# Attention-recurrence layer with routed mixture of experts and gated per-layer input

A Trainium2 kernel in Tile, and a series of changes to it. Each change is traced through the code, then its result is given.

The kernel mixes attention and a recurrence, projects the result into `h`, routes 256 tokens to 32 experts, and applies a gated per-layer input. In the expert phase, PE's `gather` selects token columns with split `h` tiles from `prep`; Activation and DVE evacuate them into `xsT`, copy each expert's slots into `xs`, and PE's `stage1` multiplies them by streamed weights. The generator `finish` applies Silu, transposes and stores the hidden values, one segment per `step()` call through the deque `todo`. SP, PE, DVE and Activation follow code order under `manual_schedule`; Tile adds the semaphores and makes a tile's first write wait until an earlier tile of its tag has released a slot. A second phase runs the down projections, scatters them to tokens, and computes the gate.

## The inputs

The reference program's inputs, by name, type and shape:

~~~text
x: float32 [1, 256, 2048]
p: float32 [1, 1, 256, 256]
mix_norm: float32 [1, 2048]
w_in: float32 [1, 2048, 5128]
b_forget: float32 [1, 8]
q_norm: float32 [1, 128]
k_norm: float32 [1, 128]
conv_w: float32 [1, 4, 1024]
conv_b: float32 [1, 1024]
w_rec_gate: float32 [1, 8, 128, 128]
b_rec_gate: float32 [1, 1024]
w_in_gate: float32 [1, 8, 128, 128]
b_in_gate: float32 [1, 1024]
lru_lambda: float32 [1, 1024]
w_out: float32 [1, 2048, 2048]
ffn_norm: float32 [1, 2048]
w_router_group: float32 [1, 2048, 4]
w_router_expert: float32 [1, 2048, 32]
w_expert_gate: float32 [1, 32, 2048, 256]
w_expert_up: float32 [1, 32, 2048, 256]
w_expert_down: float32 [1, 32, 256, 2048]
ple_norm: float32 [1, 2048]
w_ple_gate: float32 [1, 2048, 2048]
w_ple_up: float32 [1, 256, 2048]
~~~

## The kernel

This version passes the check below. Parts that the changes do not touch are left out, as marked.

~~~python
from collections import deque
from contextlib import ExitStack
import concourse.bass as bass
import concourse.tile as tile
from concourse import bass_utils, mybir
from concourse.bass import ds, ts
from concourse.masks import make_identity
from concourse._compat import with_exitstack
F32 = mybir.dt.float32
F32R = mybir.dt.float32r
BF16 = mybir.dt.bfloat16
I32 = mybir.dt.int32
U32 = mybir.dt.uint32
AF = mybir.ActivationFunctionType
ALU = mybir.AluOpType
AX = mybir.AxisListType
PSUM = bass.MemoryType.PSUM
P = 128
S = 256
D = 2048
KT = D // P
NH = 8
DH = 128
NE = 32
CAP = 64
EPS = 1e-6
RING = 6
RING2 = 4
RING3 = 7
NEG = 1e30
WARM = 12
LIGHT = 32
HEAVY = 4
ROUNDS = tuple((128 * r, 64, (2 * r, 2 * r + 1)) for r in range(HEAVY // 2)) + tuple(
    (64 * HEAVY + 32 * (j - HEAVY), LIGHT, tuple(range(j, j + 4))) for j in range(HEAVY, NE, 4))
SLOTS = 128 * len(ROUNDS)
BLOCKS = ((0, 512), (512, 512), (1024, 512), (1536, 256), (1792, 256))
FIXED = 4
STAGE1 = tuple((CAP, (j, j + 1)) for j in range(0, FIXED + HEAVY, 2)) + tuple(
    (LIGHT, tuple(range(j, j + 4))) for j in range(FIXED + HEAVY, NE, 4))
EARLY = (((3, 0),), ((2, 1), (3, 1)))
# ... lines 42 to 55 left out
def hymba_layer_kernel(ctx, tc, x, xT, gains, w_in, w_f, rnn_v, w_gates, qk_g, b_f, w_out,
# ... lines 57 to 59 left out
    const = ctx.enter_context(tc.tile_pool(name="const", bufs=1))
    ring = ctx.enter_context(tc.tile_pool(name="ring", bufs=RING))
    psum1 = ExitStack()
    acc = psum1.enter_context(tc.tile_pool(name="acc", bufs=4, space=PSUM))
    tps = psum1.enter_context(tc.tile_pool(name="tps", bufs=4, space=PSUM))
    slots = deque([ring] * RING)
    def slot():
        pool = slots.popleft()
        slots.append(pool)
        return pool.tile([P, 2048], F32, tag="w", name="wchunk")
    def chunk(src):
        t = slot()[:, :src.shape[1]]
        nc.sync.dma_start(t, src)
        return t
    def bank(pool, tag):
        return pool.tile([P, 512], F32, tag=tag, name=tag)
    gain_sb = const.tile([P, 3, KT], F32, name="gain_sb")
    nc.scalar.dma_start(gain_sb, gains)
    rnnv = const.tile([P, 8, 8], F32, name="rnnv")
    nc.scalar.dma_start(rnnv, rnn_v)
    qkg = const.tile([P, 2], F32, name="qkg")
    nc.scalar.dma_start(qkg, qk_g)
    bf_sb = const.tile([96, 1], F32, name="bf_sb")
    nc.scalar.dma_start(bf_sb, b_f)
    h = const.tile([P, 2, D], F32, name="h")
# ... lines 85 to 87 left out
    prep = ctx.enter_context(tc.tile_pool(name="prep", bufs=4, side="right"))
    rx_pool = phase1.enter_context(tc.tile_pool(name="mixp", bufs=1, side="right"))
    xstack = ExitStack()
    xpool = xstack.enter_context(tc.tile_pool(name="xpool", bufs=1))
    w1 = ExitStack()
    wk = w1.enter_context(tc.tile_pool(name="wk", bufs=1, side="right"))
    xh = [xpool.tile([P, 4, S], F32R, name=f"xh{c}") for c in range(4)]
    xl = [xpool.tile([P, 4, S], F32R, name=f"xl{c}") for c in range(4)]
# ... lines 96 to 111 left out
    def X(kt):
        return xh[kt // 4][:, kt % 4, :], xl[kt // 4][:, kt % 4, :]
    mh = rx_pool.tile([P, KT, S], F32R, name="mh")
    ml = rx_pool.tile([P, KT, S], F32R, name="ml")
    ident = const.tile([P, P], F32, name="ident")
    make_identity(nc, ident)
    ones = const.tile([P, P], F32, name="ones")
    nc.vector.memset(ones, 1.0)
    copied = const.tile([P, 1], F32, name="copied")
# ... lines 121 to 125 left out
    tri = const.tile([P, P], F32, name="tri")
    nc.gpsimd.memset(tri, 0.0)
    nc.gpsimd.affine_select(tri, tri, [[-1, P]], ALU.is_ge, NEG, base=0, channel_multiplier=1)
    mhalf = const.tile([P, 16], F32, name="mhalf")
    nc.gpsimd.memset(mhalf, -0.5)
    wg = wk.tile([P, 2, 8, P], F32, name="wg")
    def rsqrt_mean(dst, src, n, cnt):
        nc.gpsimd.tensor_scalar(dst, src, 1.0 / cnt, EPS, ALU.mult, ALU.add)
        nc.gpsimd.tensor_tensor(dst, dst, mhalf[:, :n], ALU.pow)
    WB = 12
    rstd = const.tile([P, 2], F32, name="rstd")
    rbc = wk.tile([P, S], F32, name="rbc")
    def load_x():
        for tb in range(2):
            nc.sync.dma_start(h[:, tb, :], x[tb * P:(tb + 1) * P, :])
        ss = wk.tile([P, 2], F32, name="ss")
        for tb in range(2):
            junk = wk.tile([P, D], BF16, tag="v", name="junk", bufs=2)
# ... lines 144 to 146 left out
        for tb in range(2):
            dg = wk.tile([P, P], F32, tag="w2", name="dg", bufs=WB)
# ... lines 149 to 151 left out
    def split_unit(raw):
        uh = prep.tile([P, 512], F32R, tag="uh", name="uh")
        ul = prep.tile([P, 512], F32R, tag="ul", name="ul")
        with tc.high_priority():
            nc.scalar.activation(uh, raw, AF.Copy)
            nc.vector.tensor_tensor(ul, raw, uh.bitcast(F32), ALU.subtract)
        return uh, ul
# ... lines 159 to 197 left out
    sp8 = wk.tile([P, 2, 8], F32, name="sp8")
    def rnn_const():
        lam = rnnv[:, 7, :]
        e = wk.tile([P, 8], F32, name="sp_e")
        nc.scalar.activation(e, lam, AF.Abs)
        nc.scalar.activation(e, e, AF.Exp, scale=-1.0)
        l1 = wk.tile([P, 8], F32, name="sp_l")
        log1p_exp_neg(nc, lambda nm: wk.tile([P, 8], F32, name=nm), l1, e)
        m = wk.tile([P, 8], F32, name="sp_m")
        nc.vector.tensor_scalar(m, lam, -1.0, 0.0, ALU.mult, ALU.max)
        nc.vector.tensor_tensor(m, m, l1, ALU.add)
        nc.vector.tensor_scalar(sp8[:, 0, :], m, 8.0, None, ALU.mult)
        nc.vector.tensor_scalar(sp8[:, 1, :], m, -8.0, None, ALU.mult)
    def w2(nm):
        return wk.tile([P, 2, S], F32, tag="w2", name=nm, bufs=WB)
    def rnn_half(n0, px, pg):
        rb = rbc[:, None, :].to_broadcast([P, 2, S])
        zs, ys = [], []
        for j in range(2):
            rxp = wk.tile([P, 2, S + 4], F32, tag="rxp", name="rxp", bufs=2)
# ... lines 218 to 271 left out
    cT = wk.tile([P, 2, NH], F32, name="cT")
    c3 = wk.tile([96, S], BF16, name="c3")
    sel = wk.tile([96, NH, P], BF16, name="sel")
    def forget():
        wfr = wk.tile([P, KT, NH], F32, tag="w2", name="wfr", bufs=WB)
        nc.scalar.dma_start(wfr, w_f)
        wf = wk.tile([P, KT, 2, NH], F32R, tag="w2", name="wf", bufs=WB)
        nc.scalar.activation(wf[:, :, 0, :], wfr, AF.Copy)
        nc.vector.tensor_tensor(wf[:, :, 1, :], wfr, wf[:, :, 0, :].bitcast(F32), ALU.subtract)
        fold8 = wk.tile([16, NH], F32, name="fold8")
        nc.vector.tensor_tensor(fold8, ident[0:16, 0:NH], ident[0:16, NH:16], ALU.add)
        sel8 = wk.tile([96, NH], F32, name="sel8")
# ... lines 284 to 290 left out
        fs = wk.tile([16, S], F32, tag="w2", name="fs", bufs=WB)
        nc.vector.tensor_tensor(fs, ps[0:16, :S], rbc[0:16, :], ALU.mult)
        fw = wk.tile([16, 12, NH], F32, tag="w2", name="fw", bufs=WB)
# ... lines 294 to 297 left out
        z, e, l1, c_sb = [wk.tile([96, S], F32, tag="w2", name=nm, bufs=WB) for nm in ("fz", "fe", "fl", "c_sb")]
# ... lines 299 to 301 left out
        log1p_exp_neg(nc, lambda nm: wk.tile([96, S], F32, tag="w2", name=nm, bufs=WB), l1, e)
# ... lines 303 to 316 left out
    gqk = wk.tile([P, 1], F32, name="gqk")
    def normed(ps, nm):
        ss = wk.tile([P, 2, 4], F32, tag="qss", name="qss", bufs=2)
        for tb in range(2):
            for hh in range(4):
                jk = wk.tile([P, P], BF16, tag="jk", name="jk", bufs=2)
                nc.scalar.activation(jk, ps[tb][:, hh * P:(hh + 1) * P], AF.Square, scale=rstd[:, tb:tb + 1],
                                     accum_out=ss[:, tb, hh:hh + 1])
        sc = wk.tile([P, 2, 4], F32, tag="qsc", name="qsc", bufs=2)
# ... lines 326 to 328 left out
        for hh in range(4):
            o = wk.tile([P, 2, P], F32, tag="qkn", name=nm, bufs=8)
# ... lines 331 to 334 left out
    def evac_v(ps):
        v = wk.tile([P, 2, 512], F32, tag="v", name="v", bufs=2)
        for tb in range(2):
            nc.scalar.activation(v[:, tb, :], ps[tb], AF.Copy, scale=rstd[:, tb:tb + 1])
        return v
    def attention(hd, qn, kn, v):
# ... lines 341 to 346 left out
        qkT = wk.tile([P, 4, P], F32, tag="qkT", name="qkT", bufs=2)
# ... lines 348 to 351 left out
        csm = wk.tile([P, 3, P], F32, tag="csm", name="csm", bufs=2)
# ... lines 353 to 359 left out
        pr = wk.tile([P, 3, P], F32, tag="pr", name="pr", bufs=2)
# ... lines 361 to 363 left out
        mx = wk.tile([P, 6], F32, tag="mx", name="mx", bufs=2)
# ... lines 365 to 374 left out
        pT = wk.tile([P, 3 * P], F32, tag="pT", name="pT", bufs=2)
# ... lines 376 to 415 left out
    def w_out_evac(nh, ps):
        for n in range(2):
            for tb in range(2):
                hs = h[:, tb, (2 * nh + n) * 512:(2 * nh + n + 1) * 512]
                nc.vector.tensor_tensor(hs, hs, ps[2 * tb + n], ALU.add)
    xstack.close()
    const2 = ctx.enter_context(tc.tile_pool(name="const2", bufs=1, reuse_waits="tile"))
    rank_bc = const2.tile([P, 2, NE], F32, name="rank_bc")
    row0 = const2.tile([P, NE], F32, name="row0")
    offi = const2.tile([P, FIXED], I32, name="offi")
    ku = const2.tile([P, NE], F32, name="ku")
    place = const2.tile([P, 3, NE], I32, name="place")
    sorted_id = const2.tile([P, NE], I32, name="sorted_id")
    slot_id = const2.tile([P, len(ROUNDS)], F32, name="slot_id")
    dest = const2.tile([P, 2, 2, 2], F32, name="dest")
    ids = const2.tile([P, NE], I32, name="ids")
    starts = const2.tile([P, NE], I32, name="starts")
    wr = const2.tile([P, 2, 2, 2], F32, name="wr")
    scat8 = const2.tile([P, S], F32R, name="scat8")
    sort_t = tri.rearrange("p (a e) -> p a e", a=4)
    cap_t = rnnv.rearrange("p a b -> p (a b)").rearrange("p (a e) -> p a e", a=2)
    overn = const2.tile([P, 1], I32, name="overn")
    off = const2.tile([P, NE], F32, name="off")
    iota = const2.tile([P, P], F32, name="iota")
    pos01 = const2.tile([P, 2, 2], F32, name="pos01")
    ring2 = ctx.enter_context(tc.tile_pool(name="ring2", bufs=RING2, reuse_waits="tile"))
# ... lines 442 to 448 left out
    ring3 = r3.enter_context(tc.tile_pool(name="ring3", bufs=RING3, reuse_waits="tile"))
    slots.extend([ring3] * RING3)
    rt = phase1.enter_context(tc.tile_pool(name="rt", bufs=1, side="right", reuse_waits="tile"))
    wrt = rt.tile([P, KT, 36], F32, name="wrt")
# ... lines 453 to 456 left out
    grp = rt.tile([P, 4, 8], F32, name="grp")
    nc.gpsimd.iota(grp, [[1, 4], [0, 8]], base=0, channel_multiplier=0, allow_small_or_imprecise_dtypes=True)
    lower = rt.tile([P, P], BF16, name="lower")
    nc.gpsimd.memset(lower, 1.0)
    nc.gpsimd.affine_select(lower, lower, [[1, P]], ALU.is_gt, 0.0, base=0, channel_multiplier=-1)
    ones_bf = rt.tile([P, P], BF16, name="ones_bf")
    nc.gpsimd.memset(ones_bf, 1.0)
    fold = rt.tile([P, 36], F32, name="fold")
    nc.vector.tensor_tensor(fold, ident[:, 0:36], ident[:, 64:100], ALU.add)
    lgs = rt.tile([P, S], F32, name="lgs")
    nc.gpsimd.memset(lgs, 0.0)
    ss2 = rt.tile([P, 2, 4], F32, name="ss2")
    w_out_steps(0, ps0, range(8))
    w_out_evac(0, ps0)
    def router_chunk(n, lg):
        hT = rt.tile([P, 4, S], F32, tag="hT", name="hT", bufs=2)
# ... lines 473 to 489 left out
        for tb in range(2):
            jk = rt.tile([P, 512], BF16, tag="rjk", name="rjk", bufs=2)
            nc.scalar.activation(jk, h[:, tb, n * 512:(n + 1) * 512], AF.Square, accum_out=ss2[:, tb, n:n + 1])
    def w_out_n(n, steps, ps):
        for st in steps:
            w = chunk(w_out[1, 4 * (n - 2) + st])
            for j in range(4):
                k = korder[4 * st + j]
                uh, ul = split_unit(w[:, j * 512:(j + 1) * 512])
                for tb in range(2):
                    c = slice(tb * P, (tb + 1) * P)
                    nc.tensor.matmul(ps[tb], mh[:, k, c], uh, start=st + j == 0, stop=False)
                    nc.tensor.matmul(ps[tb], mh[:, k, c], ul, start=False, stop=False)
                    nc.tensor.matmul(ps[tb], ml[:, k, c], uh, start=False, stop=st == 3 and j == 3)
    def w_out_n_evac(n, ps):
        for tb in range(2):
            hs = h[:, tb, n * 512:(n + 1) * 512]
            nc.vector.tensor_tensor(hs, hs, ps[tb], ALU.add)
# ... lines 508 to 522 left out
    def split_h(n):
        for tb in range(2):
            a = prep.tile([P, 512], F32R, tag="uh", name="hh")
            b = prep.tile([P, 512], F32R, tag="ul", name="hl")
            hs = h[:, tb, n * 512:(n + 1) * 512]
            nc.scalar.activation(a, hs, AF.Copy)
            nc.gpsimd.tensor_tensor(b, hs, a.bitcast(F32), ALU.subtract)
            hsplit.append((a, b))
    rstd2 = const2.tile([P, 2], F32, name="rstd2")
# ... lines 532 to 537 left out
    def keep_warm(src, cnt):
        ps = bank(acc, "acc")
        for _ in range(cnt):
            nc.tensor.matmul(ps[:, :P], ident, src, start=True, stop=True)
# ... lines 542 to 545 left out
    g8 = const2.tile([P, 2, 8], F32, name="g8")
    nc.gpsimd.memset(g8, -NEG)
    e32 = rt.tile([P, 2, NE], F32, name="e32")
    oh = const2.tile([P, 2, 2, NE], F32, name="oh")
    asg = const2.tile([P, 2, NE], BF16, name="asg")
    mg = const2.tile([P, 2, 8], F32, name="mg")
    me = const2.tile([P, 2, 8], F32, name="me")
    ig = rt.tile([P, 2, 8], U32, name="ig")
    ie = rt.tile([P, 2, 8], U32, name="ie")
    fi = const2.tile([P, 1], F32, name="fi")
    gm = const2.tile([P, 2, NE], F32, name="gm")
    gn = const2.tile([P, 2, NE], F32, name="gn")
    wt = const2.tile([P, 2, 8], F32, name="wt")
# ... lines 559 to 580 left out
    pos = rt.tile([P, 2, NE], F32, name="pos")
# ... lines 582 to 589 left out
    pj = rt.tile([P, 2, 2, NE], F32, name="pj")
# ... lines 591 to 593 left out
    skey = const2.tile([P, 3, NE], F32, name="skey")
    rks = const2.tile([P, 2, NE], F32, name="rks")
    cns = const2.tile([P, NE], F32, name="cns")
    nc.scalar.activation(rks, rk[:, :2 * NE].rearrange("p (t e) -> p t e", t=2), AF.Copy)
    nc.scalar.activation(cns, cn[:, :NE], AF.Copy)
    def by_rank():
        nc.vector.scalar_tensor_tensor(skey[:, 0, :], cns, 16384.0, ku, ALU.mult, ALU.add)
        nc.vector.tensor_scalar(skey[:, 1, :], off, 511.0, None, ALU.min)
        nc.vector.tensor_tensor(skey[:, 0, :], skey[:, 0, :], skey[:, 1, :], ALU.add)
        nc.vector.tensor_copy(skey[:, 1, FIXED:], skey[:, 0, FIXED:])
        nc.vector.memset(skey[:, 1, 0:FIXED], -1.0)
        top = skey[:, 2, :]
        for k in range(4):
            v = top[:, 8 * k:8 * k + 8]
            nc.vector.max(v, skey[:, 1, :])
            if k < 3:
                nc.vector.scalar_tensor_tensor(skey[:, 1, :], skey[:, 1, :], v[:, 7:8], skey[:, 1, :], ALU.is_lt, ALU.mult)
        nc.vector.tensor_copy(ku[:, 0:FIXED], skey[:, 0, 0:FIXED])
        nc.vector.tensor_copy(ku[:, FIXED:], top[:, 0:NE - FIXED])
        nc.vector.tensor_copy(starts, ku)
        nc.vector.tensor_scalar(ids, starts, 9, 31, ALU.logical_shift_right, ALU.bitwise_and)
    def by_rank_rest():
# ... lines 616 to 625 left out
        cmp = srt.tile([P, 2, NE * FIXED], F32, tag="cmp", name="few")
        a = cmp[:, 0, :].rearrange("p (u s) -> p u s", s=FIXED)
        b = cmp[:, 1, :].rearrange("p (s u) -> p s u", s=FIXED)
        nc.vector.tensor_tensor(a, ku[:, None, 0:FIXED].to_broadcast([P, NE, FIXED]),
                                ku[:, :, None].to_broadcast([P, NE, FIXED]), ALU.is_gt)
# ... lines 631 to 643 left out
    def token_weights():
        nc.vector.tensor_tensor(wt[:, :, 0:1], me[:, :, 1:2], me[:, :, 0:1], ALU.subtract)
        nc.vector.tensor_tensor(g8[:, :, 0:4], g8[:, :, 0:4], mg[:, :, 0:1].to_broadcast([P, 2, 4]), ALU.subtract)
        for tb in range(2):
            r = rstd2[:, tb:tb + 1]
            nc.scalar.activation(wt[:, tb, 1:2], wt[:, tb, 0:1], AF.Exp, scale=r)
            nc.scalar.activation(g8[:, tb, 4:8], g8[:, tb, 0:4], AF.Exp, scale=r, accum_out=wt[:, tb, 2:3])
        nc.vector.tensor_scalar(gn, asg, -1000.0, 1000.0, ALU.mult, ALU.add)
        nc.vector.tensor_tensor(rank_bc, gn, rks, ALU.add)
    def token_weights_rest():
        nc.vector.scalar_tensor_tensor(wt[:, :, 3:4], wt[:, :, 1:2], 1.0, wt[:, :, 2:3], ALU.add, ALU.mult)
        nc.vector.reciprocal(wt[:, :, 3:4], wt[:, :, 3:4])
        nc.vector.tensor_tensor(wt[:, :, 4:5], wt[:, :, 3:4], wt[:, :, 1:2], ALU.mult)
        for tb in range(2):
            nc.vector.tensor_scalar(gm[:, tb, :], oh[:, tb, 0, :], wt[:, tb, 3:4], None, ALU.mult)
            nc.vector.scalar_tensor_tensor(gm[:, tb, :], oh[:, tb, 1, :], wt[:, tb, 4:5], gm[:, tb, :], ALU.mult, ALU.add)
            for k in range(2):
                nc.vector.tensor_scalar(wr[:, tb, k, 0:1], wt[:, tb, 3 + k:4 + k], rstd2[:, tb:tb + 1], None, ALU.mult)
                nc.vector.tensor_copy(wr[:, tb, k, 1:2], rstd2[:, tb:tb + 1])
    def by_count():
# ... lines 664 to 667 left out
        cmp = srt.tile(wide, BF16, tag="cmp", name="cmp")
        ohd = srt.tile([P, 2, NE], F32, name="ohd")
        ord1, base1, cap1 = skey[:, 1, :], skey[:, 2, :], asg[:, 0, :]
        def dests(n, cap, start):
            nc.vector.tensor_tensor(gn, rks, cap[:, None, :].to_broadcast(two), ALU.is_ge)
            nc.vector.scalar_tensor_tensor(gn, gn, 4000.0, rks, ALU.mult, ALU.add)
            nc.vector.tensor_tensor(gn, gn, start[:, None, :].to_broadcast(two), ALU.add)
            for tb in range(2):
                nc.vector.tensor_tensor(ohd, oh[:, tb, :, :], gn[:, tb:tb + 1, :].to_broadcast(two), ALU.mult)
                nc.vector.tensor_reduce(dest[:, n, tb, :], ohd, AX.X, ALU.add)
        nc.vector.tensor_tensor(cmp, k0[:, None, :].to_broadcast(wide), k0[:, :, None].to_broadcast(wide), ALU.is_gt)
        nc.vector.tensor_reduce(ord1, cmp[:, :, FIXED:], AX.X, ALU.add)
        yield
        nc.vector.tensor_scalar(ord1, ord1, float(FIXED), None, ALU.add)
# ... lines 682 to 692 left out
        yield
        nc.vector.tensor_reduce(order_, cmp, AX.X, ALU.add)
        nc.vector.tensor_scalar(heavy, order_, float(HEAVY), None, ALU.is_lt)
        nc.vector.tensor_scalar(cap_, heavy, float(CAP - LIGHT), float(LIGHT), ALU.mult, ALU.add)
# ... lines 697 to 705 left out
        cmp = srt.tile(wide, BF16, tag="cmp", name="cmp")
        nc.vector.tensor_tensor(cmp, ranks[:, :, None].to_broadcast(wide), order_[:, None, :].to_broadcast(wide), ALU.is_equal)
        nc.vector.tensor_tensor(cmp, cmp, ranks[:, None, :].to_broadcast(wide), ALU.mult)
        yield
        nc.vector.tensor_reduce(free, cmp, AX.X, ALU.add)
        nc.vector.tensor_copy(sorted_id, free)
        nc.vector.tensor_tensor(free, cns, cap_, ALU.subtract)
        over = srt.tile(wide, BF16, tag="cmp", name="over")[:, 0:4, :]
# ... lines 714 to 717 left out
    def scatter_map():
        slots.remove(ring3)
        held = ring3.tile([P, 8, S], F32R, tag="w", name="held")
# ... lines 721 to 723 left out
        for k in range(2):
            for tb in range(2):
                dg = mw.tile([P, P], F32, tag="q", name="dg")
                nc.vector.tensor_scalar(dg, ident, dest[:, 1, tb, k:k + 1], None, ALU.mult)
                nc.tensor.matmul(pt[:, (2 * k + tb) * P:(2 * k + tb + 1) * P], ones, dg, start=True, stop=True)
        rows = srt.tile([P, 2, S], F32, tag="cmp", name="rows")
# ... lines 730 to 737 left out
    dram = ctx.enter_context(tc.tile_pool(name="dram", bufs=1, space=bass.MemoryType.DRAM))
    h1 = dram.tile([P, 2, D], F32, name="h1")
# ... lines 740 to 743 left out
    mw = moe.enter_context(tc.tile_pool(name="mw", bufs=2, side="right", reuse_waits="tile"))
    gath = ExitStack()
    xsp = gath.enter_context(tc.tile_pool(name="xsp", bufs=1, side="right", reuse_waits="tile"))
    ahead, gates, gate_pools = {}, [], []
    xsT = [xsp.tile([P, 2, 512], F32, name=f"xsT{g}") for g in range(2)]
    with ExitStack() as early:
        for i, keys in enumerate(EARLY):
            pool = early.enter_context(tc.tile_pool(name=f"early{i}", bufs=len(keys), side="right", reuse_waits="tile"))
            for key in keys:
                ahead[key] = pool.tile([P, 2048], F32, tag="w", name="wchunk")
# ... lines 754 to 760 left out
        for e, q in sum(EARLY, ()):
            nc.sync.dma_start(ahead[e, q], w_gu[e, q])
    g = 2
    for i, keys in enumerate(EARLY):
        pool = gath.enter_context(tc.tile_pool(name=f"xsp{i}", bufs=1, side="right", reuse_waits="tile"))
        xsT += [pool.tile([P, 2, 512], F32, name=f"xsT{g + k}") for k in range(2 * len(keys))]
        g += 2 * len(keys)
    srt = gath.enter_context(tc.tile_pool(name="srt", bufs=1, side="right", reuse_waits="tile"))
    p_s1, p_y, p_o, p_t = [moe.enter_context(tc.tile_pool(name=n, bufs=2, space=PSUM, reuse_waits="tile"))
# ... lines 770 to 772 left out
    sel01 = [xsp.tile([P, 512], F32R, name=f"sel01{tb}") for tb in range(2)]
    def select(half):
        if half:
            nc.vector.tensor_scalar(pos01, pos01, -float(S), None, ALU.add)
        for tb in range(2):
            sl = sel01[tb][:, half * S:(half + 1) * S]
            nc.vector.tensor_scalar(sl, iota256, pos01[:, tb, 0:1], None, ALU.is_equal)
            nc.vector.scalar_tensor_tensor(sl, iota256, pos01[:, tb, 1:2], sl.bitcast(F32), ALU.is_equal, ALU.add)
    select(0)
    def split_for(i):
        if i % 2 == 1 and i < 13:
            split_h((i + 3) // 2 % 4)
    def gather(i):
        half, g = divmod(i, 8)
        ps = bank(p_t, "t") if g % 2 == 0 else bank(p_o, "o")
        cols = slice(half * S, (half + 1) * S)
        for j in range(2):
            c = slice(((2 * g + j) % 4) * P, ((2 * g + j) % 4 + 1) * P)
            for tb in range(2):
                a, b = hsplit[2 * (i // 2) + tb]
                nc.tensor.matmul(ps[:, j * S:(j + 1) * S], a[:, c], sel01[tb][:, cols], start=tb == 0, stop=False)
                nc.tensor.matmul(ps[:, j * S:(j + 1) * S], b[:, c], sel01[tb][:, cols], start=False, stop=tb == 1)
        split_for(i)
        return ps
    def evacuate(i, ps):
        half, g = divmod(i, 8)
        cols = slice(half * S, (half + 1) * S)
        for j in range(2):
            gn_ = gain_sb[:, 1, 2 * g + j:2 * g + j + 1]
            if j == 0:
                nc.scalar.activation(xsT[g][:, j, cols], ps[:, j * S:(j + 1) * S], AF.Copy, scale=gn_)
            else:
                nc.vector.tensor_scalar(xsT[g][:, j, cols], ps[:, j * S:(j + 1) * S], gn_, None, ALU.mult)
    def engine_of(r):
        return nc.scalar if r in (1, 3) else nc.vector
    def offsets(r):
        width, who = STAGE1[r]
        eng = engine_of(r)
        if r < FIXED // 2:
            return [eng.value_load(offi[0:1, u:u + 1], min_val=0, max_val=CAP * (FIXED - 1)) for u in who]
        return [eng.value_load(starts[0:1, u:u + 1], min_val=0, max_val=512 - width) for u in who]
    def copies(r, g, offs):
        width = STAGE1[r][0]
        xs = xsp.tile([P, 2, P], F32, tag="xs", name="xs", bufs=3)
        for i, o in enumerate(offs):
            to, src = xs[:, :, i * width:(i + 1) * width], xsT[g][:, :, ds(o, width)]
            if engine_of(r) is nc.scalar:
                nc.scalar.activation(to, src, AF.Copy)
            else:
                nc.vector.tensor_copy(to, src)
        return xs
    def stage1(r, g, xs, ws, s1):
        width = STAGE1[r][0]
        for j in range(2):
            kt = 2 * g + j
            for i, w in enumerate(ws):
                k = (kt % 4) * 512
                nc.tensor.matmul(s1[i * width:(i + 1) * width, :], xs[:, j, i * width:(i + 1) * width], w[:, k:k + 512],
                                 start=kt == 0, stop=kt == KT - 1)
    def slot_masks(r):
        masks = []
        for tb in range(2):
            q = mw.tile([P, 2, P], F32, tag="q", name="q")
            d = mw.tile([P, 2], F32, tag="d", name="d")
            nc.gpsimd.tensor_scalar(d, dest[:, 0, tb, :], float(-P * r), None, ALU.add)
            for k in range(2):
                nc.gpsimd.tensor_scalar(q[:, k, :], iota, d[:, k:k + 1], None, ALU.is_equal)
            masks.append(q)
        return masks
    def slot_scalars(masks):
        pt = bank(p_t, "t")
        for tb, q in enumerate(masks):
            for k in range(2):
                nc.tensor.matmul(pt[:, 0:2], q[:, k, :], wr[:, tb, k, :], start=tb + k == 0, stop=tb + k == 2)
        sc = mw.tile([P, 2], F32, tag="sc", name="sc")
        nc.vector.tensor_copy(sc, pt[:, 0:2])
        return sc
    store, scat = [], []
    def hold(p):
        if p == 0:
            for f in range(2):
                slots.remove(ring3)
                store.append(ring3.tile([P, 2048], F32, tag="w", name="store")[:, :SLOTS + LIGHT])
    def finish(r, masks):
        width, who = STAGE1[r]
        s1 = banks.pop(r)
        sc = slot_scalars(masks)
        sg = mw.tile([P, 256], F32, tag="sg", name="sg")
        nc.scalar.activation(sg, s1[:, 0:256], AF.Silu, scale=sc[:, 1:2])
        yield
        hid = mw.tile([P, 256], F32, tag="hid", name="hid")
        nc.vector.scalar_tensor_tensor(hid, s1[:, 256:512], sc[:, 0:1], sg, ALU.mult, ALU.mult)
        pt = bank(p_t, "t")
        for f in range(2):
            nc.tensor.transpose(pt[:, f * P:(f + 1) * P], hid[:, f * P:(f + 1) * P], ident)
        yield
        for i, u in enumerate(who):
            at = [nc.scalar.value_load(place[0:1, k, u:u + 1], min_val=0, max_val=m)
                  for k, m in enumerate((LIGHT, SLOTS - LIGHT, SLOTS)) if width == CAP or k == 1]
            for f in range(2):
                part = pt[:, f * P + i * width:f * P + (i + 1) * width]
                if width == CAP:
                    nc.scalar.activation(store[f][:, ds(at[1], LIGHT)], part[:, ds(at[0], LIGHT)], AF.Copy)
                    nc.scalar.activation(store[f][:, ds(at[2], LIGHT)], part[:, LIGHT:], AF.Copy)
                else:
                    nc.scalar.activation(store[f][:, ds(at[0], LIGHT)], part, AF.Copy)
            yield
    def down(r, b):
        c0, cn = BLOCKS[b]
        first, width, who = ROUNDS[r]
        per = 1024 // cn
        y = bank(p_y, "y")
        ws = []
        for i, j in enumerate(who):
            if i % per == 0:
                both = slot()[:, :2 * cn * min(per, len(who))].rearrange("p (i f) -> p i f", f=2 * cn)
            ex = nc.sync.value_load(sorted_id[0:1, j:j + 1], min_val=0, max_val=NE - 1)
            nc.sync.dma_start(both[:, i % per, :], w_dn[b][ds(ex, 1)].rearrange("a p f -> p (a f)"))
            ws.append(both[:, i % per, :].rearrange("p (k f) -> p k f", k=2))
        for f in range(2):
            for i, w in enumerate(ws):
                nc.tensor.matmul(y[i * width:(i + 1) * width, :cn], store[f][:, first + i * width:first + (i + 1) * width],
                                 w[:, f, :], start=f == 0, stop=f == 1)
        yh = plb.tile([P, 512], F32R, tag="yh", name="yh")[:, :cn]
        yl = plb.tile([P, 512], F32R, tag="yl", name="yl")[:, :cn]
# ... lines 898 to 900 left out
    def scatter(o, p, *parts):
        for i, yy in enumerate(parts):
            for tb in range(2):
                nc.tensor.matmul(o[tb][:, :yy.shape[1]], scat[p][:, tb * P:(tb + 1) * P], yy, start=p + i == 0, stop=p + i == len(ROUNDS))
    u, held_up = [], [None, None]
    def ple_up(n):
        if n == 0:
            u.extend(ring2.tile([P, 2048], F32, tag="w", name="u") for _ in range(2))
            for _ in range(2):
                slots.remove(ring2)
            held_up[0] = srt.tile([P, 2 * S], F32, tag="cmp", name="pTs")
            nc.sync.dma_start(held_up[0], pT.rearrange("p a b -> p (a b)"))
        held_up[1] = gates[n // 2]
        if n % 2 == 0:
            slots.append(gate_pools[n // 2])
        ph, pl = [t.rearrange("p (a b) -> p a b", a=2) for t in split_unit(held_up[0])]
        units = [split_unit(held_up[1][:, (2 * (n % 2) + k) * 512:(2 * (n % 2) + k + 1) * 512]) for k in range(2)]
        for tb in range(2):
            ps = bank(p_o, "o")
            cs = slice(tb * P, (tb + 1) * P)
            for k in range(2):
                uh, ul = units[k]
                nc.tensor.matmul(ps, ph[:, k, cs], uh, start=k == 0, stop=False)
                nc.tensor.matmul(ps, ph[:, k, cs], ul, start=False, stop=False)
                nc.tensor.matmul(ps, pl[:, k, cs], uh, start=False, stop=k == 1)
            nc.scalar.activation(u[tb][:, n * 512:(n + 1) * 512], ps, AF.Copy)
    def s1_bank(r):
        return bank(p_y, "y") if r in (2, 3) else bank(p_s1, "s1")
    order.close()
    order.enter_context(tc.manual_schedule(engines={
        mybir.EngineType.SP, mybir.EngineType.PE, mybir.EngineType.DVE, mybir.EngineType.Activation}))
    pairs = FIXED // 2
    last = len(STAGE1) - 1
    banks, offs, who, ws, todo = {}, {}, {}, {}, deque()
    def experts(r):
        return [nc.sync.value_load(ids[0:1, u:u + 1], min_val=0, max_val=NE - 1) for u in STAGE1[r][1]]
    def fetch(r, q):
        if r < pairs:
            return [ahead[e, q] for e in STAGE1[r][1]]
        if q == 0:
            who[r] = experts(r)
        got = []
        for e in who[r]:
            got.append(slot())
            nc.sync.dma_start(got[-1], w_gu[ds(e, 1), q].rearrange("a p f -> p (a f)"))
        return got
    def step():
        while todo and next(todo[0], todo) is todo:
            todo.popleft()
    hold(0)
    counts = by_count()
    for r in range(pairs):
        offs[r] = offsets(r)
        banks[r] = s1_bank(r)
    ps = gather(0)
    evacuate(0, ps)
    for i in range(16):
        g = i % 8
        first = pairs * (i // 8)
        if i == 8:
            for r in range(pairs, 2 * pairs):
                banks[r] = s1_bank(r)
        nxt = gather(i + 1) if i < 15 else None
        xs = [copies(r, g, offs[r]) for r in range(first, first + pairs)]
        if i < 15:
            evacuate(i + 1, nxt)
        for r in range(first, first + pairs):
            if g % 2 == 0:
                ws[r] = fetch(r, g // 2)
            stage1(r, g, xs[r - first], ws[r], banks[r])
        if i == 0:
            by_rank()
        elif i == 1:
# ... lines 974 to 980 left out
        if i == 6:
            select(1)
            for r in range(pairs, 2 * pairs):
                offs[r] = offsets(r)
            masks = slot_masks(0)
        if i == 7:
# ... lines 987 to 991 left out
        if i >= 8:
            step()
    offs[2 * pairs] = offsets(2 * pairs)
    parts = scatter_map()
    for r in range(2 * pairs, last + 1):
        banks[r] = s1_bank(r)
        if r > 2 * pairs:
            todo.append(finish(r - 1, masks))
        for g in range(8):
            if g % 2 == 0:
                ws[r] = fetch(r, g // 2)
            xs = copies(r, g, offs[r])
            stage1(r, g, xs, ws[r], banks[r])
            if r == 2 * pairs and g in (0, 4):
                todo.append(finish(r - 2 + g // 4, slot_masks(r - 2 + g // 4)))
            step()
            if r > 2 * pairs and g >= 3:
                next(parts, None)
            if r == last - 1 and g % 2 == 0:
                ple_up(g // 2)
            if r < last and g == 6:
                offs[r + 1] = offsets(r + 1)
        masks = slot_masks(r)
    order.close()
# ... lines 1016 to 1019 left out
    plb = moe.enter_context(tc.tile_pool(name="plb", bufs=2, side="right", reuse_waits="tile"))
    z = plb.tile([P, 2, D], F32, name="z", bufs=1)
    ss3 = plb.tile([P, 2, len(BLOCKS)], F32, name="ss3", bufs=1)
    rstd3 = plb.tile([P, 2], F32, name="rstd3", bufs=1)
    end = len(BLOCKS) - 1
    def gate_block(b):
        c0, cn = BLOCKS[b]
        th = plb.tile([P, 4, S], F32R, tag="th", name="th")
        tl = plb.tile([P, 4, S], F32R, tag="tl", name="tl")
# ... lines 1029 to 1041 left out
        for tb in range(2):
            jk = plb.tile([P, 512], BF16, tag="jk", name="jk", bufs=1)
# ... lines 1044 to 1048 left out
    def gate_chunk(b, n):
        kn = BLOCKS[b][1] // P * 512
        if b == 0 and n < 2:
            slots.append(gate_pools[2 + n])
            return gates[2 + n]
        if kn > 1024:
            return chunk(w_pg[b][n])
        if n % 2 == 0:
            two[:] = [slot()]
            nc.sync.dma_start(two[0][:, :2 * kn].rearrange("p (n f) -> p n f", n=2),
                              w_pg[b][n:n + 2].rearrange("n p f -> p n f"))
        return two[0][:, (n % 2) * kn:(n % 2 + 1) * kn]
    def gate_step(b, n, th, tl, w, pre=()):
        kn = BLOCKS[b][1] // P
        final = b == end and n == 3
        if final:
            units = [split_unit(w[:, j * 512:(j + 1) * 512]) for j in range(kn)]
        pool, tag = (p_s1, "s1") if n % 2 == 0 else (p_t, "t")
        parts = [(tb, 0, 512, bank(pool, tag)) for tb in range(2)]
        if final:
            parts[1:] = [(1, 0, 256, parts[1][3]), (1, 256, 256, bank(p_y, "y"))]
        for j, (tb, c0, cn, ps) in ([(j, q) for q in parts for j in range(kn)] if final else
                                    [(j, q) for j in range(kn) for q in parts]):
            if not final and tb == 0:
                uh, ul = pre[j] if j < len(pre) else split_unit(w[:, j * 512:(j + 1) * 512])
            elif final:
                uh, ul = units[j]
# ... lines 1076 to 1080 left out
        for tb, c0, cn, ps in parts:
            cs = slice(n * 512 + c0, n * 512 + c0 + cn)
            zz = z[:, tb, cs]
            if b == 0:
                nc.scalar.activation(zz, ps[:, :cn], AF.Copy)
            else:
                nc.vector.tensor_tensor(zz, zz, ps[:, :cn], ALU.add)
            if b == end:
                eng = nc.vector if final or (n == 2) else nc.gpsimd
                nc.scalar.activation(zz, zz, AF.Sigmoid, scale=rstd3[:, tb:tb + 1])
                eng.tensor_tensor(zz, zz, u[tb][:, cs], ALU.mult)
                eng.tensor_tensor(zz, zz, h[:, tb, cs], ALU.add)
                nc.sync.dma_start(out[tb * P:(tb + 1) * P, cs], zz)
    t, two = None, []
    ready = down(0, 0)
    for b, (c0, cn) in enumerate(BLOCKS):
        o = [bank(p_o, "o") for _ in range(2)]
        for r in range(1, len(ROUNDS)):
            step = b > 0 and r % 2 == 0
            if step:
                w = gate_chunk(b - 1, r // 2 - 1)
                pre = [split_unit(w[:, j * 512:(j + 1) * 512]) for j in range(min(2, w.shape[1] // 512))]
            nxt = down(r, b)
            scatter(o, *ready)
            ready = nxt
            if step:
                gate_step(b - 1, r // 2 - 1, *t, w, pre)
            if b == 0 and r == 2:
                for _ in finish(last, masks):
                    pass
        scatter(o, *ready)
# ... lines 1112 to 1116 left out
        t = gate_block(b)
    ws = [gate_chunk(end, n) for n in range(4)]
    for n in range(4):
        gate_step(end, n, *t, ws[n])
    moe.close()
    r3.close()
    while ring3 in slots:
        slots.remove(ring3)
    def overflow():
        st = ExitStack()
        p_s1, p_y, p_o, p_t = [st.enter_context(tc.tile_pool(name=n, bufs=2, space=PSUM, reuse_waits="tile"))
                               for n in ("q_s1", "q_y", "q_o", "q_t")]
        mw = st.enter_context(tc.tile_pool(name="ov", bufs=2, side="right", reuse_waits="tile"))
        hd1 = mw.tile([P, 2, D], F32, name="hd1", bufs=1)
        nc.sync.dma_start(hd1, h1)
        vals = mw.tile([P, 2, 128], F32, tag="ow", name="vals")
        caps = cap_t[:, 0, :]
        for k, pat in enumerate(([[0, 4], [1, NE]], [[CAP, 4], [0, NE]])):
            nc.gpsimd.iota(vals[:, k, :], pat, base=0, channel_multiplier=0, allow_small_or_imprecise_dtypes=True)
        first = vals[:, 1, :].rearrange("p (a e) -> p a e", a=4)
        nc.vector.tensor_tensor(first, first, caps[:, None, :].to_broadcast([P, 4, NE]), ALU.add)
        inc = mw.tile([P, 4, 128], F32, tag="q", name="inc")
        overf = inc[:, 3, :]
# ... lines 1140 to 1142 left out
        lst = mw.tile([P, 2, 16], F32, tag="lst", name="lst", bufs=1)
        lsti = mw.tile([P, 2, 16], I32, tag="lsti", name="lsti", bufs=1)
# ... lines 1145 to 1151 left out
        with tc.For_i(0, nov, 1) as i:
# ... lines 1153 to 1156 left out
            rc = mw.tile([P, 8], F32, tag="orc", name="orc", bufs=1)
# ... lines 1158 to 1162 left out
            q = mw.tile([P, 2, CAP], F32, tag="q", name="oq")
            for tb in range(2):
                nc.vector.tensor_scalar(q[:, tb, :], iota[:, :CAP], rc[:, 2 + tb:3 + tb], None, ALU.is_equal)
            xs = mw.tile([P, KT, CAP], F32, tag="oxs", name="oxs", bufs=1)
            for kt in range(KT):
                pt = bank(p_t, "t")
                for tb in range(2):
                    nc.tensor.matmul(pt[:, :CAP], hd1[:, tb, kt * P:(kt + 1) * P], q[:, tb, :], start=tb == 0, stop=tb == 1)
                nc.vector.tensor_scalar(xs[:, kt, :], pt[:, :CAP], gain_sb[:, 1, kt:kt + 1], None, ALU.mult)
            pt = bank(p_t, "t")
            for tb in range(2):
                nc.tensor.matmul(pt[:CAP, 0:2], q[:, tb, :], rc[:, 4 + 2 * tb:6 + 2 * tb], start=tb == 0, stop=tb == 1)
            sc = mw.tile([P, 3], F32, tag="sc", name="osc")
# ... lines 1176 to 1180 left out
            sT = mw.tile([P, S], F32R, tag="sT", name="osT")
            nc.scalar.activation(sT[:CAP, :], pt[:CAP, :S], AF.Copy)
            s1 = bank(p_s1, "s1")
            for c in range(8):
                w = mw.tile([P, 2, 512], F32, tag="ow", name="ow")
                nc.sync.dma_start(w, w_gu[ds(ex_s, 1), c // 2][:, :, (c % 2) * 1024:(c % 2 + 1) * 1024].rearrange(
                    "a p (k f) -> p (a k) f", k=2))
                for j in range(2):
                    kt = 2 * c + j
                    nc.tensor.matmul(s1[:CAP, :], xs[:, kt, :], w[:, j, :], start=kt == 0, stop=kt == KT - 1)
            sg = mw.tile([P, 256], F32, tag="sg", name="osg")
            nc.scalar.activation(sg[:CAP, :], s1[:CAP, 0:256], AF.Silu, scale=sc[:CAP, 1:2])
            hid = mw.tile([P, 256], F32, tag="hid", name="ohid")
            nc.vector.scalar_tensor_tensor(hid[:CAP, :], s1[:CAP, 256:512], sc[:CAP, 2:3], sg[:CAP, :], ALU.mult, ALU.mult)
            pt = bank(p_t, "t")
            for f in range(2):
                nc.tensor.transpose(pt[:, f * CAP:(f + 1) * CAP], hid[:CAP, f * P:(f + 1) * P], ident[:CAP, :CAP])
            hidT = mw.tile([P, 2, CAP], F32, tag="hidT", name="ohidT")
            nc.vector.tensor_copy(hidT.rearrange("p a b -> p (a b)"), pt[:, :2 * CAP])
            for b, (c0, cn) in enumerate(BLOCKS):
                w = mw.tile([P, 2, 512], F32, tag="ow", name="owd")[:, :, :cn]
                nc.sync.dma_start(w, w_dn[b][ds(ex_s, 1)].rearrange("a p (k f) -> p (a k) f", k=2))
                y = bank(p_y, "y")[:, :cn]
                for f in range(2):
                    nc.tensor.matmul(y[:CAP, :], hidT[:, f, :], w[:, f, :], start=f == 0, stop=f == 1)
                yh = mw.tile([P, 512], F32R, tag="yh", name="oyh")[:, :cn]
                yl = mw.tile([P, 512], F32R, tag="yl", name="oyl")[:, :cn]
# ... lines 1208 to 1217 left out
    def ple_phase():
        st = ExitStack()
        ple = st.enter_context(tc.tile_pool(name="ple", bufs=1, side="right", reuse_waits="tile"))
        p_a = st.enter_context(tc.tile_pool(name="p_a", bufs=4, space=PSUM, reuse_waits="tile"))
        p_b = st.enter_context(tc.tile_pool(name="p_b", bufs=4, space=PSUM, reuse_waits="tile"))
        ss3 = ple.tile([P, 2, 4], F32, name="ss3")
        th = ple.tile([P, KT, S], F32R, name="th")
        tl = ple.tile([P, KT, S], F32R, name="tl")
# ... lines 1226 to 1238 left out
        for n in range(4):
            for tb in range(2):
                jk = ple.tile([P, 512], BF16, tag="pjk", name="pjk", bufs=1)
                nc.scalar.activation(jk, h[:, tb, n * 512:(n + 1) * 512], AF.Square, accum_out=ss3[:, tb, n:n + 1])
        rstd3 = ple.tile([P, 2], F32, name="rstd3")
        nc.vector.tensor_reduce(rstd3, ss3, AX.X, ALU.add)
        rsqrt_mean(rstd3, rstd3, 2, D)
        for n in range(4):
            ps = [bank(p_a, "a") for _ in range(2)]
            for b, (c0, cn) in enumerate(BLOCKS):
                w = slot()[:, :4 * cn]
                nc.sync.dma_start(w, w_pg[b][n])
                for j in range(cn // P):
                    kt = c0 // P + j
# ... lines 1253 to 1258 left out
            for tb in range(2):
                cs = slice(n * 512, (n + 1) * 512)
                sg = ple.tile([P, 512], F32, tag="psg", name="psg", bufs=2)
# ... lines 1262 to 1271 left out
def lay_out(i):
# ... lines 1273 to 1296 left out
    return {
# ... lines 1298 to 1305 left out
        "b_f": c(np.tile(i["b_forget"][0], 12)[:, None]),
# ... lines 1307 to 1314 left out
def kernel(**inputs):
# ... lines 1316 to 1320 left out
    args = [
        nc.dram_tensor(k, a.shape, mybir.dt.from_np(a.dtype), kind="ExternalInput").ap()
        for k, a in arrays.items()
    ]
    args.append(nc.dram_tensor("out", (S, D), F32, kind="ExternalOutput").ap())
# ... lines 1326 to 1330 left out
~~~

## The check

Each version is built for the chip and then run in the instruction-level simulator with its race detector on. The run must end, and the outputs must be finite and agree with the reference within bounds. A version can fail by a data race (a PSUM bank conflict among them), a semaphore race, a deadlock, NaN or inf, wrong values, a read of memory that it has not written, or a refusal by the build. The simulator fills memory that was never written with NaN and refuses most reads of bytes that still belong to an earlier tile. Tile gives a tile its slot at its first write; tiles of one tag take their slots in the order in which the code first writes them, while other ready work may be reordered; a deadlock over slots is found when the kernel is built.

## Change 1, to the kernel above

This one passes the check and is taken as given; some later changes start from it.

~~~diff
--- before.py
+++ after.py
@@ -792,7 +792,6 @@
                 a, b = hsplit[2 * (i // 2) + tb]
                 nc.tensor.matmul(ps[:, j * S:(j + 1) * S], a[:, c], sel01[tb][:, cols], start=tb == 0, stop=False)
                 nc.tensor.matmul(ps[:, j * S:(j + 1) * S], b[:, c], sel01[tb][:, cols], start=False, stop=tb == 1)
-        split_for(i)
         return ps
     def evacuate(i, ps):
         half, g = divmod(i, 8)
@@ -813,7 +812,7 @@
         return [eng.value_load(starts[0:1, u:u + 1], min_val=0, max_val=512 - width) for u in who]
     def copies(r, g, offs):
         width = STAGE1[r][0]
-        xs = xsp.tile([P, 2, P], F32, tag="xs", name="xs", bufs=3)
+        xs = xsp.tile([P, 2, P], F32, tag="xs", name="xs", bufs=4)
         for i, o in enumerate(offs):
             to, src = xs[:, :, i * width:(i + 1) * width], xsT[g][:, :, ds(o, width)]
             if engine_of(r) is nc.scalar:
@@ -857,7 +856,7 @@
         width, who = STAGE1[r]
         s1 = banks.pop(r)
         sc = slot_scalars(masks)
-        sg = mw.tile([P, 256], F32, tag="sg", name="sg")
+        sg = mw.tile([P, 256], F32, tag="sg", name="sg", bufs=1)
         nc.scalar.activation(sg, s1[:, 0:256], AF.Silu, scale=sc[:, 1:2])
         yield
         hid = mw.tile([P, 256], F32, tag="hid", name="hid")
@@ -903,13 +902,14 @@
             for tb in range(2):
                 nc.tensor.matmul(o[tb][:, :yy.shape[1]], scat[p][:, tb * P:(tb + 1) * P], yy, start=p + i == 0, stop=p + i == len(ROUNDS))
     u, held_up = [], [None, None]
+    def ple_in():
+        held_up[0] = srt.tile([P, 2 * S], F32, tag="cmp", name="pTs")
+        nc.sync.dma_start(held_up[0], pT.rearrange("p a b -> p (a b)"))
     def ple_up(n):
         if n == 0:
             u.extend(ring2.tile([P, 2048], F32, tag="w", name="u") for _ in range(2))
             for _ in range(2):
                 slots.remove(ring2)
-            held_up[0] = srt.tile([P, 2 * S], F32, tag="cmp", name="pTs")
-            nc.sync.dma_start(held_up[0], pT.rearrange("p a b -> p (a b)"))
         held_up[1] = gates[n // 2]
         if n % 2 == 0:
             slots.append(gate_pools[n // 2])
@@ -952,22 +952,24 @@
     for r in range(pairs):
         offs[r] = offsets(r)
         banks[r] = s1_bank(r)
-    ps = gather(0)
-    evacuate(0, ps)
+    evacuate(0, gather(0))
+    xs = [copies(r, 0, offs[r]) for r in range(pairs)]
     for i in range(16):
         g = i % 8
         first = pairs * (i // 8)
         if i == 8:
             for r in range(pairs, 2 * pairs):
                 banks[r] = s1_bank(r)
-        nxt = gather(i + 1) if i < 15 else None
-        xs = [copies(r, g, offs[r]) for r in range(first, first + pairs)]
+        now = xs
         if i < 15:
-            evacuate(i + 1, nxt)
+            evacuate(i + 1, gather(i + 1))
+            ahead_of = pairs * ((i + 1) // 8)
+            xs = [copies(r, (i + 1) % 8, offs[r]) for r in range(ahead_of, ahead_of + pairs)]
+            split_for(i + 1)
         for r in range(first, first + pairs):
             if g % 2 == 0:
                 ws[r] = fetch(r, g // 2)
-            stage1(r, g, xs[r - first], ws[r], banks[r])
+            stage1(r, g, now[r - first], ws[r], banks[r])
         if i == 0:
             by_rank()
         elif i == 1:
@@ -1007,6 +1009,8 @@
             step()
             if r > 2 * pairs and g >= 3:
                 next(parts, None)
+            if r == last - 2 and g == 0:
+                ple_in()
             if r == last - 1 and g % 2 == 0:
                 ple_up(g // 2)
             if r < last and g == 6:
~~~

## Change 2, to the kernel above

~~~diff
--- before.py
+++ after.py
@@ -813,7 +813,7 @@
         return [eng.value_load(starts[0:1, u:u + 1], min_val=0, max_val=512 - width) for u in who]
     def copies(r, g, offs):
         width = STAGE1[r][0]
-        xs = xsp.tile([P, 2, P], F32, tag="xs", name="xs", bufs=3)
+        xs = xsp.tile([P, 2, P], F32, tag="xs", name="xs", bufs=4)
         for i, o in enumerate(offs):
             to, src = xs[:, :, i * width:(i + 1) * width], xsT[g][:, :, ds(o, width)]
             if engine_of(r) is nc.scalar:
@@ -857,7 +857,7 @@
         width, who = STAGE1[r]
         s1 = banks.pop(r)
         sc = slot_scalars(masks)
-        sg = mw.tile([P, 256], F32, tag="sg", name="sg")
+        sg = mw.tile([P, 256], F32, tag="sg", name="sg", bufs=1)
         nc.scalar.activation(sg, s1[:, 0:256], AF.Silu, scale=sc[:, 1:2])
         yield
         hid = mw.tile([P, 256], F32, tag="hid", name="hid")
~~~

The change raises the `xs` tiles of `copies` from three buffers to four and lowers the `sg` tile of `finish` from two buffers to one. Two things are to be checked: whether `xsp` with a fourth `xs` buffer fits beside the other SBUF pools live with it, and whether each `sg` is read for `hid` before the next `finish` needs the slot.

An `xs` tile is `[P, 2, P]` in `F32`, so 2 × 128 × 4 = 1,024 bytes per partition; an `sg` tile is `[P, 256]` in `F32`, also 1,024 bytes. `mw` opens with `bufs=2`, so `sg` falls from 2,048 to 1,024 bytes while `xs` grows from 3,072 to 4,096. Both pools stand on `side="right"`, `mw` directly before `xsp`, and `mw` stays open until `moe.close()`. Wherever `xsp` is live, the two sums cancel, so the early pools and `srt` above them find the same room.

In `finish`, Activation's Silu writes `sg`, a `yield` follows, and the next segment's `hid` instruction on DVE is its only reader. `step()` advances only `todo[0]` and pops it when exhausted. A heavy `finish` has four segments and a light one six, so the next Silu is emitted at least three steps after that `hid`. The slot's release therefore depends on an earlier DVE instruction, whose inputs `s1`, `sc` and `sg` are all produced earlier still.

Verdict: it passes the check.

Result: the version passed the check.

## Change 3, to the kernel above

~~~diff
--- before.py
+++ after.py
@@ -857,7 +857,7 @@
         width, who = STAGE1[r]
         s1 = banks.pop(r)
         sc = slot_scalars(masks)
-        sg = mw.tile([P, 256], F32, tag="sg", name="sg")
+        sg = mw.tile([P, 256], F32, tag="sg", name="sg", bufs=1)
         nc.scalar.activation(sg, s1[:, 0:256], AF.Silu, scale=sc[:, 1:2])
         yield
         hid = mw.tile([P, 256], F32, tag="hid", name="hid")
~~~

The change gives the `sg` tile in `finish` one buffer in place of the two that pool `mw` provides by default. Two things are to be checked: whether the `hid` instruction that reads `sg` precedes the next `finish`'s Silu in program order, and whether the wait for the single `sg` slot can always be satisfied under the manual schedule.

Each `finish` writes `sg` once, with the Silu on Activation, and reads it once, in the `scalar_tensor_tensor` on DVE that makes `hid` after the first `yield`. `step()` calls `next` on `todo[0]` alone and moves on only when that generator is exhausted. A heavy `finish` has four segments and a light one six, so at least two more segments follow `hid` before another Silu is emitted. From `r = 5` on, each round queues six segments and calls `step()` eight times, and `finish(last, masks)` is emitted only in the later block loop. Program order is `hid`, then the next Silu.

With one slot, that Silu waits on Activation for the previous `hid` on DVE. That `hid` needs its own Silu, `sc` from the same first segment, the finished `s1` bank, and one of two `hid` slots whose earlier readers are the transposes of a preceding `finish`. All of these stand ahead of the waiting Silu in code, and DVE issues in code order. No path leads from `hid` back to the waiting instruction, so the wait ends.

Verdict: it passes the check.

Result: the version passed the check.

## Change 4, on top of change 1

~~~diff
--- before.py
+++ after.py
@@ -812,7 +812,7 @@
         return [eng.value_load(starts[0:1, u:u + 1], min_val=0, max_val=512 - width) for u in who]
     def copies(r, g, offs):
         width = STAGE1[r][0]
-        xs = xsp.tile([P, 2, P], F32, tag="xs", name="xs", bufs=4)
+        xs = xsp.tile([P, 2, P], F32, tag="xs", name="xs", bufs=3)
         for i, o in enumerate(offs):
             to, src = xs[:, :, i * width:(i + 1) * width], xsT[g][:, :, ds(o, width)]
             if engine_of(r) is nc.scalar:
~~~

The change lowers the `xs` tiles of `copies` from four buffers to three, while the loop still makes the next step's copies before the current `stage1` calls. Two things are to be checked: whether a slot for each new `xs` is released by instructions that precede its first write in code order, and whether each `now` tile keeps its bytes until its `stage1` matmuls have read them.

Each step but the last makes two `xs` tiles; number them in write order, with 0 and 1 made before the loop, so step i reads tiles 2i and 2i+1 and writes 2i+2 and 2i+3. With three slots, tile n takes the slot of tile n−3. Tile 2i+2 waits for tile 2i−1, read by `stage1` in step i−1, which precedes it in code. Tile 2i+3 waits for tile 2i, whose `stage1` comes later in step i.

That forward wait sits on Activation, since the second round is 1 or 3 in `engine_of`. PE reaches the needed `stage1` after `gather(i + 1)`, which was emitted before the waiting copy. The matmuls read tile 2i, copied by DVE in the preceding step or before the loop, and weights brought by SP or already in `ahead`. None of these needs an Activation instruction behind the waiting copy, so the wait ends.

The `now` tiles are safe because a tile's release depends on all its accessors, including matmuls emitted later. Tile 2i+3 cannot overwrite tile 2i until they have read it. After the loop, one tile per `g` is read at once.

Verdict: it passes the check.

Result: the version passed the check.

## Change 5, on top of change 1

~~~diff
--- before.py
+++ after.py
@@ -910,6 +910,8 @@
             u.extend(ring2.tile([P, 2048], F32, tag="w", name="u") for _ in range(2))
             for _ in range(2):
                 slots.remove(ring2)
+            held_up[0] = srt.tile([P, 2 * S], F32, tag="cmp", name="pTs")
+            nc.sync.dma_start(held_up[0], pT.rearrange("p a b -> p (a b)"))
         held_up[1] = gates[n // 2]
         if n % 2 == 0:
             slots.append(gate_pools[n // 2])
~~~

The change makes `ple_up(0)` allocate and load `pTs` again, in addition to the allocation and load that `ple_in` makes two rounds of `STAGE1` before the last. Two things are to be checked: whether the first `pTs` releases its `cmp` slot in `srt` without having a reader, and whether `split_unit(held_up[0])` reads the second `pTs` only after its DMA has landed.

`STAGE1` has ten rounds, so `last` is 9. `ple_in()` loads the first `pTs` at `r == 7`, `g == 0`, at the same place and with the same DMA as in the version it starts from. `ple_up(0)` runs at `r == 8`, `g == 0`, and rebinds `held_up[0]` before any `split_unit(held_up[0])`, so the first tile's only accessor is its DMA. A release depends on a tile's accessors, here that one write; no reader is required. The DMA was issued on SP a round earlier, so the single `cmp` slot frees once it has landed, and nothing emitted after the second load has to run first.

The second `pTs` is written by the same transfer of `pT` into the released slot. Its readers are the `nc.scalar.activation` and `nc.vector.tensor_tensor` in `split_unit`, called for n = 0 to 3. Tile records the read after write and waits on the transfer's semaphore. The Trainium skill's page "DMA: Bandwidth & Descriptors" says the full count of 16 means all data has landed. Both loads carry the same input, so `ph` and `pl` keep their values.

Verdict: it passes the check.

Result: the version passed the check.
